# A change to a kernel

A Trainium2 kernel in raw Bass. Each change is traced through the code before it is run; then its result is given, and at the end why.

## The inputs

From the reference program:

~~~python
D_MODEL = 1024
BATCH = 1
SEQ = 256
DEPTH = 1
CHUNK = 64
D_MIX = D_MODEL
GM_GROUPS = 8
GM_GROUP_DIM = 64
GM_WIDTH = GM_GROUPS * GM_GROUP_DIM
GM_BLOCK = 128
DN_HEADS = 4
DN_HEAD_DIM = 128
DN_WIDTH = DN_HEADS * DN_HEAD_DIM
DN_CONV = 4
D_IN = 2 * GM_WIDTH + 4 * DN_WIDTH + 2 * DN_HEADS
D_FF = 2816
EPS = 1e-6
DEPTH_2 = 2
HEAD_DIM = 64
FOX_HEADS = 8
FOX_WIDTH = FOX_HEADS * HEAD_DIM
POOL_GROUPS = 4
POOL_WINDOWS = (2, 4, 8, 16)
POOL_WIDTH = D_MODEL - FOX_WIDTH
POOL_GROUP_DIM = POOL_WIDTH // POOL_GROUPS
Q_BLOCK = 128
IN_COLS = 4 * FOX_WIDTH + FOX_HEADS + POOL_WIDTH
SPLITS = (FOX_WIDTH, 2 * FOX_WIDTH, 3 * FOX_WIDTH, 4 * FOX_WIDTH, 4 * FOX_WIDTH + FOX_HEADS)
RWKV_HEADS = D_MODEL // HEAD_DIM
DECAY_LORA = 64
AAA_LORA = 64
MV_LORA = 32
GATE_LORA = 160
D_FF_2 = -(-(8 * D_MODEL) // (3 * 256)) * 256
RMS_EPS = 1e-6
GN_EPS = 64e-5
N_EVEN = (DEPTH_2 + 1) // 2
N_ODD = DEPTH_2 // 2
_drawn_inputs = setup_inputs
def setup_inputs(seed=0):
    out = dict(first_inputs(seed))
    for name, value in second_inputs(seed + 1).items():
        if name != "x":
            out[name + "_2"] = value
    return out
def setup_inputs(seed=0):
    import zlib
    import numpy as np
    out = dict(_drawn_inputs(seed))
    spreads = {}
    factors = {'gm_ln_b': 6.432,
     'hy_q_gain_2': 4.054,
     'hy_k_gain_2': 4.273,
     'rw_k_k_2': 6.054,
     'rw_ln_b_2': 6.831}
    for name, (base, spread) in spreads.items():
        noise = np.random.default_rng([zlib.crc32(name.encode()), seed]).standard_normal(out[name].shape)
        drawn = base * np.exp(spread * noise) if base else spread * noise
        out[name] = __import__('jax').numpy.asarray(drawn.astype(out[name].dtype))
    for name, factor in factors.items():
        out[name] = (out[name] * factor).astype(out[name].dtype)
    return out
~~~

## The kernel

This version passes the check below. Parts that the changes do not touch are left out, as marked.

~~~python
import itertools
from contextlib import ExitStack
import numpy as np
import concourse.bass as bass
from concourse import mybir
P = 128
TOK = 256
TT = TOK // P
D = 1024
KT = D // P
FF = 2816
GROUPS = FF // 256
# ... lines 13 to 75 left out
def shape_constants():
# ... lines 77 to 79 left out
    parts = {
        "ident": i == j,
# ... lines 82 to 118 left out
CONSTS, CONST_AT = shape_constants()
VEC = [("ffn1_norm", 8), ("mix_norm", 8), ("ffn2_norm", 8), ("mix_norm_2a", 8), ("ffn_norm_2a", 8),
       ("mix_norm_2b", 8), ("ffn_norm_2b", 8), ("conv", 48), ("pool_scale", 4), ("q_gain", 1), ("k_gain", 1),
       ("mu", 48), ("w0", 8), ("a0", 8), ("k_k", 8), ("k_a", 8), ("r_k", 8), ("ln_w", 8), ("ln_b", 8), ("final_norm", 8), ("fox_gain", 8)]
VEC_AT = {}
_n = 0
for _name, _w in VEC:
    VEC_AT[_name] = _n
    _n += _w
VEC_COLS = _n
# ... lines 129 to 140 left out
def build(nc, stream, consts, vectors, x_in, rows, kept_x, out):
# ... lines 142 to 153 left out
    with ctx:
# ... lines 155 to 163 left out
        x = sb("x", [P, TT, D])
        con = sb("con", [P, CONSTS.shape[1]])
        vec = sb("vec", [P, VEC_COLS])
        stat = sb("stat", [P, 64])
        H_AT = 23040
# ... lines 169 to 177 left out
        psum = ctx.enter_context(nc.psum_tensor("psum", [P, 8, 512], F32))
        def const(name, n=P):
            return con[:, CONST_AT[name]:CONST_AT[name] + n]
# ... lines 181 to 189 left out
        xn = area(0, TT, D)
        fin = area(20480, D)
        diagonal = area(8192, TT, P)
        R = area(8448, TOK)
        junk = area(6144, TT, D)
# ... lines 195 to 197 left out
        S = {}
        def s(name):
            if name not in S:
                S[name] = sem(name)
            return S[name]
        raw_loaded = [sem(f"raw_loaded{i}") for i in range(RAW)]
        for n in ("high_made", "low_made", "chunk_used", "const_loaded", "x_loaded", "stored",
                  "x_ready", "rms_squares", "rms_root", "rms_scale", "rows_scaled", "turned", "h_high", "h_low",
                  "act_step", "dve_step", "eps_ready"):
            s(n)
        x_ready = S["x_ready"]
        high_made, low_made, chunk_used = S["high_made"], S["low_made"], S["chunk_used"]
# ... lines 210 to 219 left out
        def high(eng, c, i=None):
# ... lines 221 to 225 left out
            nc.scalar.activation(whi[:, slot, :], raw[:, c % RAW, :], ACT.Copy).then_inc(high_made, 1)
# ... lines 227 to 249 left out
        def ffn_tile(slot, bank, k, j):
            w = (slice(None), slot, slice(k * 256 + j * P, k * 256 + j * P + P))
            nc.tensor.matmul(psum[:, bank, :].rearrange("p (a n) -> p a n", a=2), whi[w], f_both[:, :, k, :], start=k == 0, stop=False,
                             skip_group_check=True)
            return nc.tensor.matmul(psum[:, bank, 0:TOK], wlo[w], f_hi[:, k, :], start=False, stop=k == KT - 1, skip_group_check=True)
        def ffn_columns(slot, banks, wait=None):
# ... lines 256 to 259 left out
                    mm = ffn_tile(slot, banks[j], k, j)
            return mm
        def columns_out(slot, bank, hi=hhi, lo=hlo, halves=(0, 1), wait=None):
            for j in halves:
                for k in range(KT):
                    if wait and j == 0:
                        wait(k)
                    w = (slice(None), slot, slice(k * 256 + j * P, k * 256 + j * P + P))
# ... lines 268 to 273 stand in the diff
                    if wait and m == 0:
                        wait(k)
                    w = (slice(None), slot, slice(k * 256, k * 256 + n))
                    t = (slice(None), k, slice(m * P, m * P + P))
                    mm = three_passes(psum[:, bank, m * 256:m * 256 + n], whi[w], wlo[w], hi[t], lo[t],
                                      False, k == order[0], k == order[-1])
            return mm
        TURN_BANK = (4, 5, 2, 3)
        OUT_KIND = {"mix1": "w_out", "fox": "hy_w_out", "rwkv": "rw_o"}
        HALVES = [(0, 0), (1, 0), (0, 1), (1, 1)]
        scale_at, root_at = {0: 0}, {0: 0}
        for st_, n_ in norm_of.items():
            scale_at[n_ + 1] = scale_at[n_] + {"fox": 7, "rwkv": 3}.get(st_[0], 4)
            root_at[n_ + 1] = root_at[n_] + (2 if st_[0] == "fox" else 1)
        NORMS = ["ffn1_norm", "mix_norm", "ffn2_norm", "mix_norm_2a", "ffn_norm_2a", "mix_norm_2b", "ffn_norm_2b"]
        def pieces(stage):
            if STAGES[stage][0] == "ffn":
                return [[(m, slice(j * 256, j * 256 + 256)) for m in range(TT)] for j in range(4)]
            return [[(m, slice(half * 512, half * 512 + 512))] for m, half in HALVES]
        SQUARES, SUMS = {}, {}
        for stage_, st_ in enumerate(STAGES):
            if st_[0] != "rms":
# ... lines 296 to 298 left out
                SUMS[n_] = ops // TT
        def mean_squares(eng, n, stage):
            nc.scalar.activation(stat[:, 40 + n:41 + n], stat[:, 63:64], ACT.Sqrt)
            eng.wait_ge(S["rms_scale"], scale_at[n])
            at = [16, 20]
            for i, part in enumerate(pieces(stage)):
                eng.wait_ge(x_ready, 4 * (stage - 1) + i + 1)
                for m, cols in part:
                    nc.scalar.activation(junk[:, m, cols], x[:, m, cols], ACT.Square, scale=1.0 / 32,
                                         accum_out=stat[:, at[m]:at[m] + 1]).then_inc(S["rms_squares"], 1)
# ... lines 309 to 314 stand in the diff
                                    AX_X, ALU.add).then_inc(S["rms_scale"], 1)
# ... lines 316 to 324 stand in the diff
                m, half = HALVES[i]
                cols = slice(half * 512, half * 512 + 512)
                eng.wait_ge(x_ready, ready + i + 1)
                nc.scalar.activation(junk[:, m, cols], x[:, m, cols], ACT.Square, scale=1.0 / 32,
                                     accum_out=stat[:, to + 4 * m + half:to + 4 * m + half + 1]).then_inc(S["rms_squares"], 1)
            def high_half(half):
                eng.wait_ge(S["turned"], 4 * n + 2 * half + 2)
                for k in range(4 * half, 4 * half + 4):
                    nc.scalar.activation(h[:, k, :], bank2(k // 2)[:, k % 2, :], ACT.Copy,
                                         scale=vec[:, gain + k:gain + k + 1]).then_inc(S["h_high"], 1)
            def root(count):
                eng.wait_ge(S["rms_scale"], scale_at[n] + count)
                nc.scalar.activation(stat[:, 2:4], stat[:, 0:2], ACT.Sqrt, bias=stat[:, 63:64]).then_inc(S["rms_root"], 1)
            rms = STAGES[stage - 1][0] == "rms"
            first = base - 4 if rms else base
            nc.scalar.activation(stat[:, 40 + n:41 + n], stat[:, 63:64], ACT.Sqrt)
            eng.wait_ge(S["rms_scale"], scale_at[n])
# ... lines 342 to 355 left out
        def halves_vector(eng, n, stage, gain, R):
            def low_half(half):
                for k in range(4 * half, 4 * half + 4):
                    eng.wait_ge(S["h_high"], 8 * n + k // 2 * 2 + 2)
                    nc.vector.scalar_tensor_tensor(out=hlo[:, k, :], in0=bank2(k // 2)[:, k % 2, :],
                                                   scalar=vec[:, gain + k:gain + k + 1], in1=hhi[:, k, :].bitcast(F32),
                                                   op0=ALU.mult, op1=ALU.subtract).then_inc(S["h_low"], 1)
            def inverse_root(step, squares, at, to):
                eng.wait_ge(S["rms_squares"], squares)
                nc.vector.tensor_reduce(stat[:, 0:2], stat[:, at:at + 8].rearrange("p (m i) -> p m i", m=2)[:, :, 0:2],
                                        AX_X, ALU.add).then_inc(S["rms_scale"], 1)
                eng.wait_ge(S["rms_root"], root_at[n] + step // 2 + 1)
                nc.vector.reciprocal(stat[:, to:to + 2], stat[:, 2:4]).then_inc(S["rms_scale"], 1)
                eng.wait_ge(S["rms_scale"], scale_at[n] + step + 2)
# ... lines 370 to 373 left out
            else:
# ... lines 375 to 378 left out
                for m, half in HALVES:
                    xs = x[:, m, half * 512:half * 512 + 512]
                    nc.vector.scalar_tensor_tensor(out=xs, in0=xs, scalar=stat[:, 12 + m:13 + m],
# ... lines 382 to 384 left out
                nc.vector.tensor_tensor(stat[:, 4:6], stat[:, 12:14], stat[:, 14:16], ALU.mult).then_inc(S["rms_scale"], 1)
                eng.wait_ge(S["rms_scale"], scale_at[n] + 5)
            for m in range(TT):
                ins = nc.vector.tensor_scalar(diagonal[:, m, :], const("ident"), stat[:, 4 + m:5 + m], None, ALU.mult)
            ins.then_inc(S["rms_scale"], 1)
        def first_lows(eng, n, gain, tiles):
            for k in tiles:
                eng.wait_ge(S["h_high"], 8 * n + k // 2 * 2 + 2)
                nc.vector.scalar_tensor_tensor(out=hlo[:, k, :], in0=bank2(k // 2)[:, k % 2, :],
                                               scalar=vec[:, gain + k:gain + k + 1], in1=hhi[:, k, :].bitcast(F32),
                                               op0=ALU.mult, op1=ALU.subtract).then_inc(S["h_low"], 1)
        def scale_row(eng, n, R, bank):
            eng.wait_ge(s("r_spread"), spread_at[n])
            nc.vector.tensor_copy(R, psum[:, bank, 0:TOK]).then_inc(S["rms_scale"], 1)
            eng.wait_ge(S["rms_scale"], scale_at[n + 1])
# ... lines 400 to 402 left out
        def turn_half(eng, n, ready, i):
            m, half = HALVES[i]
            eng.wait_ge(x_ready, ready + i + 1)
            for k in range(4 * half, 4 * half + 4):
                at = (k % 2) * 256 + m * P
                mm = nc.tensor.transpose(psum[:, k // 2, at:at + P], x[:, m, k * P:(k + 1) * P], const("ident"))
            mm.then_inc(S["turned"], 1)
        def first_projection(eng, name, n, ready):
            c, b = CH[name], proj_bank(name)
            eng.wait_ge(low_made, LOWS[c])
            for k in range(KT):
                if k == 4:
                    turn_half(eng, n, ready, 3)
                eng.wait_ge(S["h_low"], 8 * n + k + 1)
# ... lines 417 to 427 left out
                eng.wait_ge(S["h_high"], 8 * n + k + 1)
                for j in range(2):
                    mm = nc.tensor.matmul(bank2(b)[:, j, :], raw[:, c % RAW, k * 256 + j * P:k * 256 + j * P + P], h[:, k, :],
                                          start=(k, j) == (0, 0), stop=k == KT - 1, skip_group_check=True)
            mm.then_inc(chunk_used, 1)
        def norm_tensor(eng, n):
            if n:
                eng.wait_ge(S["h_low"], 8 * n)
# ... lines 436 to 442 stand in the diff
                mm.then_inc(S["turned"], 1)
        def pieces_scalar(eng, n, stage, highs):
            gain = VEC_AT[NORMS[n]]
            def square(j):
                if stage:
                    eng.wait_ge(x_ready, 4 * (stage - 1) + j + 1)
                for m in range(TT):
                    nc.scalar.activation(junk[:, m, j * 256:j * 256 + 256], x[:, m, j * 256:j * 256 + 256], ACT.Square,
                                         scale=1.0 / 32, accum_out=stat[:, 16 + 4 * m + j:17 + 4 * m + j])\
                        .then_inc(S["rms_squares"], 1)
            def high_piece(j):
                eng.wait_ge(S["turned"], 4 * n + j + 1)
                for k in (2 * j, 2 * j + 1):
                    nc.scalar.activation(f_hi[:, k, :], bank2(TURN_BANK[j])[:, k % 2, :], ACT.Copy,
                                         scale=vec[:, gain + k:gain + k + 1]).then_inc(S["h_high"], 1)
            nc.scalar.activation(stat[:, 40 + n:41 + n], stat[:, 63:64], ACT.Sqrt)
            eng.wait_ge(S["rms_scale"], scale_at[n])
# ... lines 460 to 472 left out
            else:
                eng.wait_ge(S["x_loaded"], 16)
                for c in range(2):
                    for j in range(4):
# ... lines 477 to 481 left out
                        nc.scalar.activation(whi[:, c, cols], raw[:, c, cols], ACT.Copy).then_inc(s("first_high"), 1)
# ... lines 483 to 486 left out
            eng.wait_ge(S["rms_scale"], scale_at[n] + 1)
            nc.scalar.activation(stat[:, 2:4], stat[:, 0:2], ACT.Sqrt, bias=stat[:, 63:64]).then_inc(S["rms_root"], 1)
            if stage:
                highs.upto(c + 3)
        def pieces_vector(eng, n, stage, factor):
            gain = VEC_AT[NORMS[n]]
            def low_piece(j):
                for k in (2 * j, 2 * j + 1):
                    eng.wait_ge(S["h_high"], 8 * n + 2 * j + 2)
                    nc.vector.scalar_tensor_tensor(out=f_lo[:, k, :], in0=bank2(TURN_BANK[j])[:, k % 2, :],
                                                   scalar=vec[:, gain + k:gain + k + 1], in1=f_hi[:, k, :].bitcast(F32),
                                                   op0=ALU.mult, op1=ALU.subtract).then_inc(S["h_low"], 1)
            def first_low(c, j):
# ... lines 500 to 503 left out
                if j == 3:
                    eng.wait_ge(s("first_low"), 4 * c + 4)
                    nc.vector.tensor_copy(stat[:, 58:59], stat[:, 62:63]).then_inc(low_made, 1)
# ... lines 507 to 520 left out
            nc.vector.tensor_reduce(stat[:, 0:2], stat[:, 16:24].rearrange("p (m i) -> p m i", m=2), AX_X, ALU.add)\
                .then_inc(S["rms_scale"], 1)
            eng.wait_ge(S["rms_root"], root_at[n] + 1)
            nc.vector.reciprocal(stat[:, 4:6], stat[:, 2:4]).then_inc(S["rms_scale"], 1)
            eng.wait_ge(S["rms_scale"], scale_at[n] + 2)
            nc.vector.tensor_scalar(stat[:, 6:8], stat[:, 4:6], factor, None, ALU.mult)
            for m in range(TT):
                ins = nc.vector.tensor_scalar(diagonal[:, m, :], const("ident"), stat[:, 4 + m:5 + m], None, ALU.mult)
            ins.then_inc(S["rms_scale"], 1)
            scale_row(eng, n, R, 4)
        def turn_piece(eng, n, stage, j):
# ... lines 532 to 535 left out
            for k in (2 * j, 2 * j + 1):
                for m in range(TT):
                    at = (k % 2) * 256 + m * P
                    mm = nc.tensor.transpose(psum[:, TURN_BANK[j], at:at + P], x[:, m, k * P:(k + 1) * P], const("ident"))
            mm.then_inc(S["turned"], 1)
        def spread_scale(eng, n, bank):
            eng.wait_ge(s("masks_loaded"), 16)
            eng.wait_ge(S["rms_scale"], scale_at[n + 1] - 1)
            nc.tensor.matmul(psum[:, bank, 0:TOK], const("ones"), diagonal.rearrange("p m t -> p (m t)"), start=True, stop=True)\
# ... lines 545 to 547 left out
        def ffn_tensor(eng, f, n, stage):
# ... lines 549 to 587 left out
            for k in range(KT):
# ... lines 589 to 592 left out
                eng.wait_ge(S["h_low"], 8 * n + k + 1)
# ... lines 594 to 603 left out
            eng.wait_ge(S["rms_scale"], scale_at[n + 1])
# ... lines 605 to 611 left out
        def ffn_scalar(eng, f, highs):
            silu_done, act_high, product = s("ffn_silu_done"), s("ffn_act_high"), s("ffn_product")
            c0 = CH[("gate", f, 0)]
            def right_half(c, g, which, i=None):
# ... lines 616 to 619 left out
                nc.scalar.activation(aside[:, which, :, :], psum[:, 2 * which:2 * which + 2, TOK:2 * TOK], ACT.Copy).then_inc(s("ffn_right"), 1)
# ... lines 621 to 624 left out
            def act_highs(c, g, i=None):
# ... lines 626 to 630 left out
                nc.scalar.activation(ahi[:, b, :, :], act[:, b, :].rearrange("p (a b) -> p a b", a=2), ACT.Copy)\
# ... lines 632 to 664 left out
        def ffn_vector(eng, f, n, next_lows=None):
# ... lines 666 to 668 left out
            def group(c, g, i=None):
# ... lines 670 to 674 left out
                nc.vector.tensor_tensor(left, left, aside[:, 0, :, :], ALU.add).then_inc(s("ffn_sum"), 1)
# ... lines 676 to 682 left out
                nc.vector.tensor_tensor(left, left, aside[:, 1, :, :], ALU.add).then_inc(s("ffn_sum"), 1)
# ... lines 684 to 699 left out
            for piece, (m, half) in enumerate(HALVES):
# ... lines 701 to 705 left out
                nc.vector.scalar_tensor_tensor(out=xs, in0=psum[:, down_bank(f, m, half), :], scalar=stat[:, 6 + m:7 + m],
                                               in1=xs, op0=ALU.mult, op1=ALU.add).then_inc(x_ready, 1)
# ... lines 708 to 727 left out
        def plain_columns(slot, bank, h, wait=None, parts=range(4)):
# ... lines 729 to 736 left out
        def plain_tokens(slot, bank, h, wait=None, n=256, parts=range(4)):
# ... lines 738 to 767 left out
        def add_out(eng, kind, j):
            projected(eng, (kind, 0, j))
            xs = x[:, :, j * 256:(j + 1) * 256]
            nc.vector.tensor_tensor(xs, xs, bank2(6 + j % 2), ALU.add).then_inc(x_ready, 1)
# ... lines 772 to 829 left out
        def mix1_scalar(eng, highs, st):
# ... lines 831 to 846 left out
            nc.scalar.activation(ba_l, ba_abs, ACT.Ln, bias=stat[:, 62:63]).then_inc(s("m1_sp"), 1)
# ... lines 848 to 883 left out
            def from_state(c):
# ... lines 885 to 888 left out
                for h in range(4):
                    nc.scalar.activation(OQ[r, h, :], psum[r, 1, h * P:(h + 1) * P], ACT.Copy,
                                         scale=ex[r, c // 2, 0, h:h + 1]).then_inc(s("m1_oq"), 1)
# ... lines 892 to 904 left out
            nc.scalar.activation(lnr[:, 0:2], mv.rearrange("p (m k) -> p m k", m=2)[:, :, 1], ACT.Sqrt,
                                 bias=stat[:, 63:64]).then_inc(s("m1_lnroot"), 1)
# ... lines 907 to 914 left out
            def high_a(j):
                eng.wait_ge(s("m1_gated"), j + 1)
                nc.scalar.activation(hhi[:, 2 * j:2 * j + 2, :], yraw[:, 2 * j:2 * j + 2, :], ACT.Copy).then_inc(s("m1_yhi"), 1)
            high_a(0)
            for b in range(2):
                eng.wait_ge(s("m1_oturned"), b + 1)
                nc.scalar.activation(hhi[:, 4 + 2 * b:6 + 2 * b, :], bank2(1 + b), ACT.Copy).then_inc(s("m1_yhi"), 1)
            gelu(1, yraw[:, 2:4, :])
            high_a(1)
        def mix1_vector(eng, st):
# ... lines 925 to 930 left out
            for k in range(KT):
                nc.vector.scalar_tensor_tensor(out=hs[:, k, :], in0=bank2(k // 2)[:, k % 2, :], scalar=vec[:, gain + k:gain + k + 1],
                                               in1=R_mix, op0=ALU.mult, op1=ALU.mult).then_inc(S["h_low"], 1)
# ... lines 934 to 986 left out
            nc.vector.tensor_tensor(Dm, bank8(0), over8("half_masked"), ALU.add).then_inc(s("m1_dlog"), 1)
# ... lines 988 to 1012 left out
            def level(n_):
                for g in range(2):
                    eng.wait_ge(s("m1_tsum"), 2 * n_ + g + 1)
                    e, sums = slice(4 * g, 4 * g + 4), bank8(INVERSE_BANK[g])[:, 0:4, :]
                    if n_ == len(LEVELS) - 1:
                        nc.vector.tensor_tensor(TTm[:, e, :], TTm[:, e, :], sums, ALU.add).then_inc(s("m1_tnew"), 1)
                    else:
                        nc.vector.tensor_tensor(Tm[:, e, :], Tm[:, e, :], sums, ALU.add).then_inc(s("m1_tnew"), 1)
# ... lines 1021 to 1127 left out
        def mix1_tensor(eng, st):
# ... lines 1129 to 1135 left out
                    mm = nc.tensor.transpose(bank4(4 + b)[:, g, :], ws[:, 4 * b + g, :], const("ident"))
                mm.then_inc(s("m1_wturned"), 1)
            project(eng, W_IN(12), plain_tokens, n=8, h=hs, wait=lambda k: eng.wait_ge(S["h_low"], 8 * n + k + 1))
# ... lines 1139 to 1175 left out
                    mm = nc.tensor.transpose(bank4((2, 5)[m])[:, h, :], qkv[:, t0 + h, m * P:(m + 1) * P], const("ident"))
# ... lines 1177 to 1311 left out
        def mix1_pool(eng):
            eng.wait_ge(s("m1_lt"), 1)
            for n_ in range(1, len(LEVELS)):
                for g in range(2):
                    eng.wait_ge(s("m1_xsum"), 2 * n_ + g - 1)
                    nc.gpsimd.tensor_tensor(LT_now[:, 4 * g:4 * g + 4, :], LTm[:, 4 * g:4 * g + 4, :],
                                            four(const(f"half{LEVELS[n_]}", 64)), ALU.mult).then_inc(s("m1_level_masked"), 1)
# ... lines 1319 to 1341 left out
        def fox_scalar(eng, highs, st):
# ... lines 1343 to 1362 left out
            nc.scalar.activation(f_l, f_abs, ACT.Ln, bias=stat[:, 62:63]).then_inc(s("m2_l"), 1)
# ... lines 1364 to 1372 left out
            for b in range(4):
                eng.wait_ge(s("m2_sums"), b + 1)
                nc.scalar.activation(frs[:, 2 * b:2 * b + 2, :], bank2(b), ACT.Sqrt, scale=1.0 if b < 2 else 1.0 / 64,
                                     bias=stat[:, 60:61] if b < 2 else stat[:, 63:64]).then_inc(s("m2_root"), 1)
# ... lines 1377 to 1385 left out
            for u, (m, heads) in enumerate(UNITS):
# ... lines 1387 to 1397 left out
                nc.scalar.activation(FT[:, u % 2, :], psum[:, 2 + u % 2, :], ACT.Copy).then_inc(s("m2_pt"), 1)
            eng.wait_ge(chunk_used, CH[N(7)] + 1)
            for b in range(2):
                eng.wait_ge(s("m2_pooled"), b + 1)
                for g in (2 * b, 2 * b + 1):
                    nc.scalar.activation(hhi[:, 4 + g, :], bank2(b)[:, g % 2, :], ACT.Copy,
                                         scale=vec[:, VEC_AT["pool_scale"] + g:VEC_AT["pool_scale"] + g + 1])\
                        .then_inc(s("m2_yhi"), 1)
            for b in range(2):
                eng.wait_ge(s("m2_oturned"), b + 1)
                nc.scalar.activation(hhi[:, 2 * b:2 * b + 2, :], bank2(2 + b), ACT.Copy).then_inc(s("m2_yhi"), 1)
        def fox_vector(eng, st):
            halves_vector(eng, norm_of[st], STAGES.index(st), VEC_AT["fox_gain"], R_fox)
# ... lines 1411 to 1421 left out
            for m in range(2):
                ins = nc.vector.scalar_tensor_tensor(out=mh8(f_y)[:, m, :], in0=bank2(proj_bank(N(8)))[:, m, 0:8],
                                                     scalar=stat[:, 4 + m:5 + m], in1=fb[:, 0:8], op0=ALU.mult, op1=ALU.add)
# ... lines 1425 to 1432 left out
            steps(nc.vector.tensor_tensor(f_n, f_n, f_l, ALU.add))
# ... lines 1434 to 1438 left out
            for b in range(4):
# ... lines 1440 to 1443 left out
                gain = VEC_AT["q_gain" if b < 2 else "k_gain"]
                nc.vector.scalar_tensor_tensor(out=fqk[:, t, :], in0=fqk[:, t, :], scalar=vec[:, gain:gain + 1],
# ... lines 1446 to 1452 left out
            for g0, dst in enumerate((WA, WB, WA, WB)):
                back = 2 ** g0
                steps(nc.vector.tensor_tensor(dst[:, g0:4, 16:272], src[:, g0:4, 16:272], src[:, g0:4, 16 - back:272 - back],
                                              ALU.add))
                src = dst
            for g, t in enumerate((WA, WB, WA, WB)):
                inv = const("pool", 64)[:, 16 * g:16 * g + 16]
# ... lines 1460 to 1464 left out
            def logits(u):
# ... lines 1466 to 1471 left out
                mask = const("causal") if m == 0 else const("zero_causal", 256)
                mask = mask.rearrange("p (a k) -> p a k", a=1).broadcast_to((P, nh, keys))
                nc.vector.tensor_tensor(L3, psum[:, u % 2, :].rearrange("p (h k) -> p h k", h=nh), mask, ALU.add)\
# ... lines 1475 to 1489 left out
            for b in range(2):
                eng.wait_ge(s("m2_yhi"), 2 * b + 2)
                for g in (2 * b, 2 * b + 1):
                    nc.vector.scalar_tensor_tensor(out=hlo[:, 4 + g, :], in0=bank2(b)[:, g % 2, :],
                                                   scalar=vec[:, VEC_AT["pool_scale"] + g:VEC_AT["pool_scale"] + g + 1],
# ... lines 1495 to 1500 left out
        def fox_tensor(eng, st):
# ... lines 1502 to 1510 left out
            for b in range(4):
                eng.wait_ge(s("m2_sq"), b + 1)
                nc.tensor.matmul(psum[:, b, :], const("same64"), fsq[:, 2 * b:2 * b + 2, :], start=True, stop=True)\
# ... lines 1514 to 1520 left out
            def logits(u):
# ... lines 1522 to 1525 left out
                for k, h in enumerate(heads):
# ... lines 1527 to 1529 left out
                    mm = nc.tensor.matmul(o, nlfB[:, 0, h * P:(h + 1) * P], const("upto_all", keys), start=False, stop=m == 0)
                    if m == 1:
                        mm = nc.tensor.matmul(o[:, P:2 * P], nlfB[:, 1, h * P:(h + 1) * P], const("upto_all"), start=False,
# ... lines 1533 to 1544 left out
            for u, (m, heads) in enumerate(UNITS):
# ... lines 1546 to 1550 left out
                for k in range(4):
                    mm = nc.tensor.transpose(bank4(2 + u % 2)[:, k, :], FP[:, u % 2, k * P:(k + 1) * P], const("ident"))
# ... lines 1553 to 1565 left out
            for b in range(2):
                for k in range(2):
                    for m in range(2):
                        mm = nc.tensor.transpose(psum[:, 2 + b, k * 256 + m * P:k * 256 + m * P + P],
                                                 yo[:, m, (2 * b + k) * P:(2 * b + k) * P + P], const("ident"))
# ... lines 1571 to 1582 left out
        shifted = area(12288, 8, 256)
        variant_x = [area(H_AT + KT * TOK * i, KT, TOK) for i in range(2)]
        ht = area(16384, 8, 257)
        sums = area(18440, 8, 256)
        rk = shifted
# ... lines 1588 to 1608 left out
        V_AT = lambda name, k: vec[:, VEC_AT[name] + k:VEC_AT[name] + k + 1]
        VARIANTS = (1, 4, 5, 2, 0, 3)
# ... lines 1611 to 1627 left out
            else:
                eng.wait_ge(chunk_used, USE[CH[RW(FIRST_OF[v] + 3)]] + 1)
        def counted(eng, name, k, chunk):
            if k < 4:
                eng.wait_ge(s(name), 2 * k)
            else:
                eng.wait_ge(s(name), 7)
                eng.wait_ge(chunk_used, chunk + 1)
# ... lines 1636 to 1642 stand in the diff
                for k in (2 * b, 2 * b + 1):
                    nc.scalar.activation(ht[:, k, 1:257], psum[:, b, (k % 2) * 256:(k % 2) * 256 + 256], ACT.Copy,
                                         scale=V_AT(NORMS[n], k)).then_inc(S["h_high"], 1)
            eng.wait_ge(s("rw_first"), 2)
            nc.scalar.activation(lw[0:64, 0, :], psum[0:64, 0, 0:256], ACT.Tanh).then_inc(s("rw_lw"), 1)
            nc.scalar.activation(lw[64:128, 0, :], psum[64:128, 0, 256:512], ACT.Copy).then_inc(s("rw_lw"), 1)
            eng.wait_ge(s("rw_first"), 3)
            nc.scalar.activation(lw[:, 1, :], psum[:, 1, 0:256], ACT.Sigmoid).then_inc(S["rw_lw"], 1)
            nc.scalar.activation(lw[0:32, 2, :], psum[0:32, 1, 256:512], ACT.Sigmoid).then_inc(S["rw_lw"], 1)
            eng.wait_ge(S["rw_lw"], 4)
            nc.scalar.activation(gm_hi, lw[:, 1, :], ACT.Copy).then_inc(S["rw_lw"], 1)
            nc.scalar.activation(gt_hi[0:32], lw[0:32, 2, :], ACT.Copy).then_inc(S["rw_lw"], 1)
# ... lines 1655 to 1663 left out
            for j in range(4):
# ... lines 1665 to 1667 left out
                read(nc.scalar.activation(kx[:, 2 * j:2 * j + 2, :], bank2(proj_bank(name)), ACT.Copy), name)
                highs.upto(CH[name] + 3)
                if j == 0:
                    eng.wait_ge(s("rw_before"), 1)
                    nc.scalar.activation(sw, sw, ACT.Exp, scale=-DECAY).then_inc(s("rw_exp"), 1)
# ... lines 1673 to 1676 left out
            for j in range(4):
# ... lines 1678 to 1681 left out
                read(nc.scalar.activation(rr[:, 2 * j:2 * j + 2, :], bank2(proj_bank(name)), ACT.Copy), name)
# ... lines 1683 to 1685 left out
            nc.scalar.activation(sw, sums, ACT.Exp, scale=DECAY).then_inc(s("rw_exp"), 1)
            eng.wait_ge(s("rw_exp"), 2)
            nc.scalar.activation(sums, sums, ACT.Exp, scale=-DECAY).then_inc(s("rw_exp"), 1)
            for j in range(4):
# ... lines 1690 to 1692 left out
                read(nc.scalar.activation(vt[:, :, j * 256:(j + 1) * 256], bank2(proj_bank(name)), ACT.Copy), name)
            def copy_bk(m, b):
                eng.wait_ge(s("rw_bkturned"), 4 * m + b + 1)
                nc.scalar.activation(bk[m][:, b // 2, (b % 2) * 512:(b % 2) * 512 + 512], psum[:, 2 + b, :], ACT.Copy)\
                    .then_inc(s("rw_bk"), 1)
            def copy_x(m, n):
                for q in range(2):
                    eng.wait_ge(s("rw_xsum"), at_level(m, n, q) + 1)
                    nc.scalar.activation(X_half[q], bank8(q), ACT.Copy).then_inc(s("rw_x"), 1)
            def copy_r(c):
                r = slice((c % 2) * 64, (c % 2) * 64 + 64)
                for h in range(2):
                    eng.wait_ge(s("rw_state_sum"), state_summed[c][h])
                    nc.scalar.activation(R_all[r, h, :, :].rearrange("p t d -> p (t d)"), psum[r, 6 + h, :], ACT.Copy)\
                        .then_inc(s("rw_r"), 1)
            def copy_u(c):
                r = slice((c % 2) * 64, (c % 2) * 64 + 64)
                for h in range(2):
                    eng.wait_ge(s("rw_usum"), 2 * c + h + 1)
                    nc.scalar.activation(U_all[r, h, :, :].rearrange("p t d -> p (t d)"), psum[r, 4 + h, :], ACT.Copy)\
                        .then_inc(s("rw_ub"), 1)
            def copy_y(c):
                m, r = c // 2, slice((c % 2) * 64, (c % 2) * 64 + 64)
                eng.wait_ge(s("rw_ysum"), c + 1)
                for h in range(2):
                    nc.scalar.activation(Y[r, m, :].rearrange("p (t h d) -> p t h d", t=8, h=2)[:, :, h, :],
                                         psum[r, 6 + h, :].rearrange("p (t d) -> p t d", t=8), ACT.Copy).then_inc(s("rw_y"), 1)
# ... lines 1720 to 1724 left out
            def deviation(w):
                eng.wait_ge(s("rw_moments"), second_of_piece(w))
                hs = slice(8 * w, 8 * w + 8)
                nc.scalar.activation(groot[:, hs], gvar[:, hs], ACT.Sqrt, scale=1.0 / 64, bias=stat[:, 59:60])\
                    .then_inc(s("rw_roots"), 1)
            def normed_turned(b):
                eng.wait_ge(s("rw_out"), b + 1)
                for k in (2 * b, 2 * b + 1):
                    nc.scalar.activation(yt[:, k, :], bank2(TURNED[b][0])[:, k % 2, :], ACT.Identity, scale=V_AT("ln_w", k),
                                         bias=V_AT("ln_b", k)).then_inc(s("rw_yt"), 1)
            def y_high(b):
                eng.wait_ge(s("rw_gated"), b + 1)
                nc.scalar.activation(hhi[:, 2 * b:2 * b + 2, :], yt[:, 2 * b:2 * b + 2, :], ACT.Copy).then_inc(s("rw_yhi"), 1)
# ... lines 1738 to 1773 left out
            normed_turned(2)
            y_high(1)
            normed_turned(3)
            eng.dma_start(x[:, :, :].rearrange("p m d -> p (m d)"), kept_x).then_inc(s("x_back"), 16)
            y_high(2)
            y_high(3)
        def rwkv_vector(eng, st):
            n = norm_of[st]
# ... lines 1782 to 1803 stand in the diff
            nc.vector.tensor_tensor(gt_lo[0:32], lw[0:32, 2, :], gt_hi[0:32].bitcast(F32), ALU.subtract).then_inc(S["rw_lwlo"], 1)
            mix_variant(4)
            eng.wait_ge(s("rw_sig"), 16)
            for k in range(8):
                ins = nc.vector.tensor_tensor_scan(sums[:, k, :], const("restart", TOK), sw[:, k, :], 0.0, ALU.mult, ALU.add)
            steps(ins)
            nc.vector.tensor_tensor(sw, sums, sw, ALU.subtract).then_inc(s("rw_before"), 1)
            for k in range(8):
                ins = nc.vector.tensor_scalar(rr[:, k, :], aa[:, k, :], 1.0, V_AT("k_a", k), ALU.subtract, ALU.mult)
# ... lines 1813 to 1819 left out
            for j in range(4):
# ... lines 1821 to 1826 left out
                nc.vector.scalar_tensor_tensor(out=kx[:, k, :], in0=rr[:, k, :], scalar=1.0, in1=kx[:, k, :],
                                               op0=ALU.add, op1=ALU.mult).then_inc(s("rw_kx"), 1)
# ... lines 1829 to 1839 left out
            eng.wait_ge(s("rw_mixed"), 48)
# ... lines 1841 to 1852 left out
            over8 = lambda name: const(name, 64).rearrange("p (a n) -> p a n", a=1).broadcast_to((P, 8, 64))
            def masked_scores(m, i_, q):
                into = (LR, AK)[i_][m][q]
                eng.wait_ge(s("rw_scores"), 4 * m + 2 * i_ + q + 1)
                for h in range(2):
                    nc.vector.tensor_tensor(into[:, 4 * h:4 * h + 4, :], bank4(2 + 2 * q + h), four(const("half_before_upto")),
                                            ALU.mult).then_inc(s("rw_masked"), 1)
            def start_turned(m, q):
                eng.wait_ge(s("rw_masked"), 8 * m + 2 * q + 2)
                steps(nc.vector.tensor_tensor(TTr_half[m][q], LR[m][q][:, :, 0:64], over8("half1"), ALU.mult))
                steps(nc.vector.tensor_tensor(TTr_half[m][q], over8("half_ident"), TTr_half[m][q], ALU.add))
# ... lines 1864 to 1866 left out
            def first_start(q):
# ... lines 1868 to 1871 left out
                steps(nc.vector.tensor_tensor(TTr_half[0][q], over8("half_ident"), TTr_half[0][q], ALU.add))
                start(0, q)
            def level_half(m, n, q):
                eng.wait_ge(s("rw_tsum"), at_level(m, n, q) + 1)
                if n == len(LEVELS) - 1:
                    nc.vector.tensor_tensor(TTr_half[m][q], TTr_half[m][q], bank8(q), ALU.add).then_inc(s("rw_tnew"), 1)
                else:
                    nc.vector.tensor_tensor(T_half[q], T_half[q], bank8(q), ALU.add).then_inc(s("rw_tnew"), 1)
# ... lines 1880 to 1885 left out
            def next_state(c):
                eng.wait_ge(s("rw_zsum"), c + 1)
                if c:
                    eng.wait_ge(s("rw_zdecayed"), c)
                    nc.vector.tensor_tensor(Z, Z_decayed, bank8(2), ALU.add).then_inc(s("rw_z"), 1)
# ... lines 1891 to 1894 left out
            def centre(w):
                eng.wait_ge(s("rw_y"), 4 * PASSES[w][0] + 4)
                y3, hs = piece(Y, w), slice(8 * w, 8 * w + 8)
                steps(nc.vector.tensor_reduce(gsum[:, hs], y3, AX_X, ALU.add))
# ... lines 1899 to 1904 left out
            def variance(w):
                eng.wait_ge(s("rw_roots"), first_of_piece(w))
                nc.vector.tensor_reduce(gvar[:, 8 * w:8 * w + 8], piece(ysq, w), AX_X, ALU.add).then_inc(s("rw_moments"), 1)
# ... lines 1908 to 1951 left out
            def gated(b):
# ... lines 1953 to 1955 left out
                steps(nc.vector.tensor_tensor(yt[:, k, :], yt[:, k, :], bank2(TURNED[b][1]), ALU.add))
# ... lines 1957 to 1965 left out
            normed(3)
            gated(1)
            y_low(0)
            gated(2)
            y_low(1)
            gated(3)
            y_low(2)
            y_low(3)
# ... lines 1974 to 1980 stand in the diff
                    eng.wait_ge(s("rw_mixed"), 8 * v + k + 1)
                    mm = nc.tensor.matmul(psum[0:width, bank, half * 256:half * 256 + 256],
                                          raw[:, c % RAW, at + k * stride:at + k * stride + width], variant_x[v % 2][:, k, :],
                                          start=k == 0, stop=k == KT - 1)
                return mm
            first(0, 0, 0, L0, 0, P, 256).then_inc(s("rw_first"), 1)
            first(1, 0, 1, L0, 0, P, 256).then_inc(s("rw_first"), 1)
            first(2, 1, 0, L0, P, P, 256).then_inc(chunk_used, 1)
# ... lines 1989 to 2000 left out
            def square_sums(b):
                eng.wait_ge(s("rw_sq"), b + 1)
                nc.tensor.matmul(psum[:, b, :], const("same64"), roots[:, 2 * b:2 * b + 2, :], start=True, stop=True)\
                    .then_inc(s("rw_sums"), 1)
            def made(v):
                return lambda k: eng.wait_ge(s("rw_mixed"), 8 * v + k + 1)
            for j in range(4):
                project(eng, RW(4 + j), plain_columns, h=variant_x[1], wait=made(3) if j == 0 else None)
# ... lines 2009 to 2012 left out
            for j in range(4):
                project(eng, RW(j), plain_columns, h=variant_x[0], wait=made(4) if j == 0 else None)
                if j == 0:
                    square_sums(3)
            for j in range(4):
                project(eng, RW(8 + j), plain_tokens, h=variant_x[1], wait=made(5) if j == 0 else None)
                if j == 1:
                    eng.wait_ge(s("rw_rk"), 8)
                    for m in range(2):
                        for k in range(8):
                            mm = nc.tensor.matmul(psum[:, 4, 16 * m + 2 * k:16 * m + 2 * k + 2], rk[:, k, m * P:(m + 1) * P],
                                                  const("same64")[:, 0:P:64], start=True, stop=True)
# ... lines 2025 to 2038 left out
            def turn(m, i_):
                eng.wait_ge(s("rw_bkT"), 2 * m + i_ + 1)
                eng.wait_ge(s("rw_masked"), 16)
                for b in (2 * i_, 2 * i_ + 1):
                    if m:
                        eng.wait_ge(s("rw_bk"), b + 1)
                    for k in range(4):
                        at = (4 * (b % 2) + k) * P
                        mm = nc.tensor.transpose(bank4(2 + b)[:, k, :], bkT[m][i_][:, at:at + P], const("ident"))
# ... lines 2048 to 2295 left out
        def _(sp):
            sp.dma_start(x[:, :, :], x_in.rearrange("(m p) d -> p m d", p=P)).then_inc(S["x_loaded"], 16)
            sp.dma_start(con[:, 0:P], consts[:, 0:P]).then_inc(S["const_loaded"], 16)
            sp.dma_start(raw[:, 0, :], stream[0]).then_inc(raw_loaded[0], 16)
            sp.dma_start(vec[:, :], vectors).then_inc(S["const_loaded"], 16)
            for c in range(1, RAW):
                sp.dma_start(raw[:, c, :], stream[c]).then_inc(raw_loaded[c], 16)
            sp.dma_start(con[:, P:], consts[:, P:]).then_inc(s("masks_loaded"), 16)
# ... lines 2304 to 2333 left out
        def _(pool):
# ... lines 2335 to 2361 left out
        def _(act_eng):
# ... lines 2363 to 2376 left out
        def _(dve):
            nc.vector.memset(stat[:, 63:64], EPS).then_inc(S["eps_ready"], 1)
            nc.vector.memset(stat[:, 62:63], 1.0).then_inc(S["eps_ready"], 1)
            nc.vector.memset(stat[:, 61:62], P * EPS).then_inc(S["eps_ready"], 1)
            nc.vector.memset(stat[:, 60:61], 64 * EPS).then_inc(S["eps_ready"], 1)
            nc.vector.memset(stat[:, 59:60], 64e-5).then_inc(S["eps_ready"], 1)
# ... lines 2383 to 2398 left out
        def _(pe):
# ... lines 2400 to 2428 left out
~~~

## The check

Each version is built for the chip and then run in the instruction-level simulator with its race detector on. The run must end, and the outputs must be finite and agree with the reference within bounds. A version can fail by a data race, a semaphore race, a deadlock, NaN or inf, wrong values, a read of memory that it has not written, or a refusal by the build. The simulator fills memory that was never written with NaN and refuses most reads of bytes that still belong to an earlier tile. The race detector takes semaphore waits and drains, with what follows from them, as order. Queue order serves between TensorE's matmuls and transposes, except in the row-tile case below; on another engine it does not order a compute instruction's write after an earlier compute instruction's read, whatever the distance. It also counts as data races, when nothing orders them, two engines on one PSUM bank and 32-partition quadrant, reads included; two matmuls from different row tiles of one tiling mode into one bank and quadrant; and two Pool instructions in which different Q7 cores both read or both write the same 16 partitions, the cores being counted from each operand's start partition. A wait on an engine's compute instruction covers its earlier compute instructions. Most reads of SBUF or PSUM bytes last written under another tensor's name are refused, padding included.

## Change 1, to the kernel above

~~~diff
--- before.py
+++ after.py
@@ -268,6 +268,9 @@
                     mm = three_passes(psum[:, bank, j * 256:(j + 1) * 256], whi[w], wlo[w], hi[:, k, :], lo[:, k, :],
                                       True, k == 0, k == KT - 1)
             return mm
+        def idle_products(count, bank):
+            for _ in range(count):
+                nc.tensor.matmul(psum[:, bank, 0:256], const("ident"), con[:, 0:256], start=True, stop=True)
         def tokens_out(slot, bank, hi=hhi, lo=hlo, n=256, halves=(0, 1), order=range(KT), wait=None):
             for m in halves:
                 for k in order:
@@ -309,6 +312,8 @@
                     at[m] += 1
             eng.wait_ge(S["rms_scale"], scale_at[n] + 1)
             nc.scalar.activation(stat[:, 2:4], stat[:, 0:2], ACT.Sqrt, bias=stat[:, 63:64]).then_inc(S["rms_root"], 1)
+            eng.wait_ge(S["rms_scale"], scale_at[n] + 2)
+            nc.scalar.activation(xn[:, 1, :], x[:, 1, :], ACT.Copy, scale=stat[:, 5:6]).then_inc(s("row1_scaled"), 1)
         def scaled_rows(eng, n):
             eng.wait_ge(S["rms_squares"], SQUARES[n])
             nc.vector.tensor_reduce(stat[:, 0:2], stat[:, 16:24].rearrange("p (m i) -> p m i", m=2)[:, :, 0:SUMS[n]],
@@ -316,9 +321,7 @@
             eng.wait_ge(S["rms_root"], root_at[n] + 1)
             nc.vector.reciprocal(stat[:, 4:6], stat[:, 2:4]).then_inc(S["rms_scale"], 1)
             eng.wait_ge(S["rms_scale"], scale_at[n] + 2)
-            for m in range(TT):
-                nc.vector.tensor_scalar(xn[:, m, :], x[:, m, :], stat[:, 4 + m:5 + m], None, ALU.mult)\
-                    .then_inc(S["rows_scaled"], 1)
+            nc.vector.tensor_scalar(xn[:, 0, :], x[:, 0, :], stat[:, 4:5], None, ALU.mult).then_inc(S["rows_scaled"], 1)
         def halves_scalar(eng, n, stage, gain, h=hhi):
             base = 4 * (stage - 1)
             def square(i, ready, to):
@@ -436,7 +439,7 @@
             for b in range(4):
                 for k in (2 * b, 2 * b + 1):
                     for m in range(TT):
-                        eng.wait_ge(S["rows_scaled"], m + 1)
+                        eng.wait_ge(S["rows_scaled"] if m == 0 else s("row1_scaled"), 1)
                         at = (k % 2) * 256 + m * P
                         mm = nc.tensor.transpose(psum[:, b, at:at + P], xn[:, m, k * P:(k + 1) * P],
                                                  const("ident"))
@@ -1636,7 +1639,7 @@
         def rwkv_scalar(eng, highs, st):
             n, stage = norm_of[st], STAGES.index(st)
             mean_squares(eng, n, stage)
-            eng.wait_ge(S["rows_scaled"], 2)
+            eng.wait_ge(S["rows_scaled"], 1)
             eng.dma_start(kept_x, x[:, :, :].rearrange("p m d -> p (m d)")).then_inc(s("x_kept"), 16)
             for b in range(4):
                 eng.wait_ge(S["turned"], 4 * n + b + 1)
@@ -1782,22 +1785,24 @@
             steps = Steps(eng, "dve_step")
             scaled_rows(eng, n)
             steps(nc.vector.memset(ht[:, :, 0:1], 0.0))
+            def mix_tile(v, k):
+                mu = VEC_AT["mu"] + 8 * VARIANTS[v] + k
+                nc.vector.scalar_tensor_tensor(out=variant_x[v % 2][:, k, :], in0=shifted[:, k, :], scalar=vec[:, mu:mu + 1],
+                                               in1=ht[:, k, 1:257], op0=ALU.mult, op1=ALU.add).then_inc(s("rw_mixed"), 1)
             for b in range(4):
                 eng.wait_ge(S["h_high"], 8 * n + 2 * b + 2)
                 for k in (2 * b, 2 * b + 1):
                     nc.vector.tensor_tensor(shifted[:, k, :], ht[:, k, 0:256], ht[:, k, 1:257], ALU.subtract)\
                         .then_inc(S["h_low"], 1)
-            eng.wait_ge(S["h_low"], 8 * n + 8)
+                    eng.wait_ge(S["h_low"], 8 * n + k + 1)
+                    mix_tile(0, k)
             nc.vector.tensor_copy(stat[:, 6:7], stat[:, 5:6]).then_inc(S["rms_scale"], 1)
-            eng.wait_ge(S["rms_scale"], scale_at[n] + 3)
             def mix_variant(v):
                 if v >= 2:
                     variant_used(eng, v - 2)
                 for k in range(8):
-                    mu = VEC_AT["mu"] + 8 * VARIANTS[v] + k
-                    nc.vector.scalar_tensor_tensor(out=variant_x[v % 2][:, k, :], in0=shifted[:, k, :], scalar=vec[:, mu:mu + 1],
-                                                   in1=ht[:, k, 1:257], op0=ALU.mult, op1=ALU.add).then_inc(s("rw_mixed"), 1)
-            for v in range(4):
+                    mix_tile(v, k)
+            for v in range(1, 4):
                 mix_variant(v)
             eng.wait_ge(S["rw_lw"], 6)
             nc.vector.tensor_tensor(gm_lo, lw[:, 1, :], gm_hi.bitcast(F32), ALU.subtract).then_inc(s("rw_lwlo"), 1)
@@ -1974,7 +1979,9 @@
             eng.wait_ge(s("x_back"), 16)
         def rwkv_tensor(eng, st):
             n = norm_of[st]
+            idle_products(6, 7)
             norm_tensor(eng, n)
+            idle_products(1, 7)
             def first(v, bank, half, c, at, width, stride):
                 plain_loaded(eng, c)
                 for k in range(KT):
~~~

### Trace

1. The diff, in order.
 - New `idle_products(count, bank)`: matmuls of `const("ident")` by `con[:, 0:256]` into `psum[:, bank, 0:256]`, with no wait and no increment.
 - `mean_squares` (ScalarE): waits `rms_scale` at `scale_at[n] + 2`, then writes `xn[:, 1, :]` and increments the new `row1_scaled`.
 - `scaled_rows` (VectorE): now writes only `xn[:, 0, :]`, with one `rows_scaled` increment in place of two.
 - `norm_tensor`: waits `rows_scaled` 1 for m = 0 and `row1_scaled` 1 for m = 1.
 - `rwkv_scalar`: the wait before the `kept_x` DMA falls from 2 to 1.
 - `rwkv_vector`: variant 0 is mixed tile by tile inside the `shifted` loop; the wait on `scale_at[n] + 3` goes; the later loop runs v = 1 to 3.
 - `rwkv_tensor`: six idle products into bank 7 before `norm_tensor`, and one after it.

2. Operands of the idle products. Both are SBUF slices of `con`, the output is 256 fp32 columns in one bank, and start and stop are both set. Columns 0:128 come under `const_loaded`, and columns 128 on come under `masks_loaded`. `spread_scale` on the same queue has `eng.wait_ge(s("masks_loaded"), 16)`, and the FFN stages use it before the RWKV stage. The reads are therefore of loaded bytes. The products are legal for TensorE.

3. Scale counts. For rwkv `scale_at[n_ + 1] = scale_at[n_] + 3`. The increments are the reduce (1), the reciprocal (2) and the `stat[:, 6:7]` copy (3), and all three remain. ScalarE waits for +1, issues the root, then waits for +2. VectorE needs `rms_root` for its reciprocal, and that root is issued before the new wait. No cycle arises: reduce, root, reciprocal, then the two row scalings.

4. Could `xn[:, 1, :]` on ScalarE be unordered? It reads `x[:, 1, :]` after `mean_squares` has waited on every x piece, and reads `stat[:, 5:6]` after the +2 wait. `xn` starts at area 0 and spans 2 x 1024 columns, to 2048. `junk` begins at 6144, so the preceding squares do not overlap. Earlier FFN uses of that region lie before the down outputs whose `x_ready` ScalarE has waited for. TensorE reads row 1 only after `row1_scaled` reaches 1. The row split is ordered on the printed lines.

5. Could the count of 1 pass early in `norm_tensor`? `rows_scaled` now receives one increment in all, and row 0 is its whole meaning. `row1_scaled` has one producer. For b = 0, k = 0, m = 0 the wait is on row 0; m = 1 waits on row 1; every later trip finds both at 1. Each value has one source, so no semaphore race appears here.

6. The DMA to `kept_x` reads x after `rows_scaled` 1. That scale follows all of `rms_squares`, and ScalarE has itself waited for all four x pieces. Both rows of x are final. ScalarE's own row-1 scaling only reads x, and the later `x_back` load comes after RWKV work that depends on the turned rows. The lower count costs no order.

7. Variant 0. For k = 0 the subtraction increments `h_low` to 8n + 1, and the next line waits for exactly that, so the same-engine write of `shifted[:, 0, :]` is covered. For k = 3 the wait is 8n + 4, and for k = 7 it is 8n + 8. `ht[:, k, 1:257]` is covered by `h_high` at 8n + 2b + 2. `rw_mixed` gets 8 increments for v = 0 and then 24 for v = 1 to 3, the same order and total. `variant_x[0]` starts at 23040 and ends at 25088, clear of `ht` (16384 to 18440) and `shifted` (12288 to 14336). The removed +3 wait guarded nothing that `mix_tile` reads: vec, ht and shifted.

8. Bank 7 and the first six idle products. `idle_products(6, 7)` comes ahead of `norm_tensor`, whose waits start with `h_low` at 8n and then `rows_scaled`. Nothing printed in `rwkv_tensor` precedes the products, so they issue right behind the preceding FFN's TensorE work. The stage before is an FFN: NORMS puts `ffn_norm_2a` before `mix_norm_2b`, and the four half pieces of `HALVES` match its output loop.

9. Who else uses bank 7 then? `ffn_vector` ends with `in0=psum[:, down_bank(f, m, half), :]`, four trips over `HALVES`, each reading a full 512-column bank and incrementing `x_ready`. The definition of `down_bank` is left out. The gate and up products take banks 0 to 3, since `aside[:, which, :, :]` is filled from `psum[:, 2 * which:2 * which + 2, TOK:2 * TOK]` for which = 0 and 1, and VectorE adds into both. The down sums, four full banks, gather over the 11 groups while gate and up of later groups run. Four banks apart from 0 to 3 are exactly 4, 5, 6 and 7, whichever order f gives them. One of the four pieces of x thus passes through bank 7.

10. Does anything order VectorE's read of bank 7 before the idle write? VectorE can read only after the last down matmul into it; TensorE, past that matmul, goes on to the idle products. The `h_low` 8n wait belongs to the previous norm and is after the products anyway. An order would need a TensorE wait on `x_ready`, and the first such tie is `rows_scaled` in `norm_tensor`, after the six. The tail of `ffn_tensor` (lines 605 to 611) is left out, but its printed waits are on `h_low` and `rms_scale` of its own norm, which precede the down sums.

11. The consequence. The Trainium skill's PSUM page states that a TensorE write and a VectorE access to one bank and quadrant at once is a collision that the hardware does not arbitrate. Here the write also has start set and covers columns 0:256 of a sum not yet added into x. If it lands first, half of that x piece becomes constants as well.

12. The single product after `norm_tensor` is behind both row waits, which follow every `x_ready`, so bank 7 is already drained of the FFN.

13. Weighing. The scalar and vector rearrangements close. The open place is the idle write into bank 7 against the FFN's final VectorE read, unordered on every schedule given the bank count in step 9. The race detector would meet that before any comparison of outputs. The remaining doubt is the unseen `down_bank`. The forecast is a data race.

Verdict before the run: it fails with a data race (chance of passing: 14 in 100).

### Result

The version failed with a data race.

~~~text
PsumBankConflict: PSUM bank conflict (core 0): DVE READ(psum) and the earlier PE WRITE(psum) both use PSUM bank 7, partitions 0-31, and nothing orders them: the earlier instruction is PE instruction #4569 and engine DVE is only synchronized with PE instructions through #4563.
Prior Instruction I-6887 :  PE Matmult out=[dt.float32@psum_set+3584:[[4096, 128], [1, 256]]] in=[dt.float32@con_set:[[2496, 128], [1, 256]], dt.float32@con_set:[[2496, 128], [1, 128]]] start_tensor_calc=True stop_tensor_calc=True tile_size=(128, 128) tile_position=(0, 0) 
Current Instruction I-2921 : DVE TensorScalarPtr wait:S[chunk_used]>=131 out=[dt.float32@x_set+1536:[[2048, 128], [1, 512]]] in=[dt.float32@psum_set+3584:[[4096, 128], [1, 512]], dt.float32@stat_set+7:[[64, 128], [1, 1]], dt.float32@x_set+1536:[[2048, 128], [1, 512]]] op0=AluOpType.mult reverse0=False op1=AluOpType.add reverse1=False apply_transpose=False is_tensor_scalar_addr=False is_scalar_tensor_tensor=True is_tensor_tensor_scan=False negate_second_output=False  update:S[x_ready]++1
~~~

## Trying a fix

Steps 9 and 10 found it. PE instruction #4569 is an idle product into bank 7 (`psum_set+3584`); the DVE read, waiting only `chunk_used>=131`, is synchronized through #4563 and adds into `x_set+1536`, the last half. TensorE needs a wait on that read's `x_ready` before the six products.

~~~diff
--- before.py
+++ after.py
@@ -1980,4 +1980,5 @@
         def rwkv_tensor(eng, st):
             n = norm_of[st]
+            eng.wait_ge(x_ready, 4 * STAGES.index(st))
             idle_products(6, 7)
             norm_tensor(eng, n)
~~~

`mean_squares` waits up to `4 * (stage - 1) + 4`, so `4 * STAGES.index(st)` counts the fourth FFN piece, whose increment comes from the bank 7 read. VectorE gets there without RWKV TensorE work, so no deadlock arises. The products still run ahead of the row waits. What remains is a hidden second fault, likely around the row 1 write on ScalarE or the earlier variant 0 mixing; steps 4 and 7 argue against both. Chance of passing: 86 in 100.

The patched version passed the check.

The run confirms that waiting for the fourth FFN piece removes the reported conflict and closes no cycle; the patched version was not run on a chip. The patch cures the fault: bank 7 holds the last piece, so the count is no higher than that read needs. It gives up the overlap of the six products with VectorE's closing adds. Placing them behind the `rows_scaled` wait would give up more.

## Why change 1 failed

The deciding rule, that two engines on one PSUM bank and 32-partition quadrant need an order, stands in the check's text and the skill's PSUM page. Before the change, RWKV's TensorE work touched bank 7 only behind the row waits of `norm_tensor`, which follow every `x_ready`. A chip is harmed: that page reports PSUM_COLLISION and wrong reads, and an early idle write would overwrite half the unread piece (not run).

The trace in hindsight. The forecast before the run was right. Steps 8 to 10 decided it. Step 9 rested on the left-out `down_bank`, inferred from banks 0 to 3 being taken; the message settles it by naming bank 7 for the last piece. Step 10 rested on the left-out tail of `ffn_tensor`; the message's "nothing orders them" settles that no wait there helped. Step 2 took from left-out lines that the FFN stages call `spread_scale` before this point; the patched version keeps those operands and passes. It also keeps the row split, the `kept_x` wait of 1, the tile-by-tile mixing and the product after `norm_tensor` in bank 7, so the checker found no fault in the parts that steps 3 to 7 and 12 argue to be safe. Step 11 is wrong that half of the x piece becomes constants: VectorE's instruction multiplies what it reads from PSUM by `stat[:, 6 + m:7 + m]` and adds the old `xs`, so an early idle write would replace the down sum for those columns, and x would be its old value plus scaled constants.

To carry over. When filler matmuls with no waits are placed at a stage boundary, find which other engine still reads or writes the chosen PSUM bank, in the quadrants the filler writes, from the stage before, and which TensorE wait follows that access; a wait issued after the filler does not protect it.
